# A change to a kernel

A Trainium2 kernel in raw Bass. Each change is traced through the code before it is run; then its result is given, and at the end why.

## The inputs

From the reference program:

~~~python
D_MODEL = 2048
BATCH = 1
SEQ = 256
DEPTH = 1
N_MEM = 256
NSA_HEADS = 16
NSA_GROUPS = 2
NSA_HPG = NSA_HEADS // NSA_GROUPS
NSA_HEAD_DIM = 128
CMP_BLOCK = 32
CMP_STRIDE = 16
CMP_HIDDEN = 256
SLC_BLOCK = 64
SLC_TOPK = 16
WINDOW = 512
Q_BLOCK = 128
SLC_Q_BLOCK = 64
FORCED_SCORE = 1e4
MLA_HEADS = 16
MLA_NOPE = 128
MLA_ROPE = 64
MLA_V = 128
MLA_KV_RANK = 512
ROPE_THETA = 10000.0
REL_BUCKETS = 32
REL_MAX_EXACT = 16
REL_MAX_DIST = 4096
MEM_HEADS = 4
MEM_HEAD_DIM = 128
PEER_HEADS = 8
PEER_N_KEYS = 128
PEER_N_EXPERTS = PEER_N_KEYS * PEER_N_KEYS
PEER_QUERY_DIM = 256
PEER_HALF = PEER_QUERY_DIM // 2
PEER_TOPK = 16
PEER_CHUNK = 128
N_BRANCHES = 2
ALPHA = (2.0 * DEPTH) ** 0.25
BETA = (8.0 * DEPTH) ** -0.25
NEG_INF = -1e30
LN_EPS = 1e-5
RMS_EPS = 1e-6
NSA_Q_COLS = NSA_HEADS * NSA_HEAD_DIM
NSA_KV_COLS = NSA_GROUPS * NSA_HEAD_DIM
NSA_GATE_COLS = 3 * NSA_HEADS
MLA_Q_COLS = MLA_HEADS * (MLA_NOPE + MLA_ROPE)
MLA_KV_COLS = MLA_KV_RANK + MLA_ROPE
~~~

The reference program's inputs, by name, type and shape:

~~~text
x: float32 [1, 256, 2048]
mem: float32 [1, 256, 2048]
rel_bias: float32 [32, 16]
w_in: float32 [1, 2048, 11376]
cmp_k_pe: float32 [1, 32, 128]
cmp_k_w1: float32 [1, 4096, 256]
cmp_k_w2: float32 [1, 256, 128]
cmp_v_pe: float32 [1, 32, 128]
cmp_v_w1: float32 [1, 4096, 256]
cmp_v_w2: float32 [1, 256, 128]
mla_kv_norm: float32 [1, 512]
mla_w_uk: float32 [1, 512, 2048]
mla_w_uv: float32 [1, 512, 2048]
w_branch_nsa: float32 [1, 2048, 2048]
w_branch_mla: float32 [1, 2048, 2048]
w_mix_out: float32 [1, 2048, 2048]
ln_mix_g: float32 [1, 2048]
ln_mix_b: float32 [1, 2048]
mem_w_q: float32 [1, 2048, 512]
mem_w_k: float32 [1, 2048, 512]
mem_w_v: float32 [1, 2048, 512]
mem_w_o: float32 [1, 512, 2048]
ln_mem_g: float32 [1, 2048]
ln_mem_b: float32 [1, 2048]
peer_w_query: float32 [1, 2048, 2048]
peer_sub_keys: float32 [1, 2, 128, 128]
peer_u: float32 [1, 16384, 2048]
peer_v: float32 [1, 16384, 2048]
ln_ffn_g: float32 [1, 2048]
ln_ffn_b: float32 [1, 2048]
~~~

## The kernel

This version passes the check below. Parts that the changes do not touch are left out, as marked.

~~~python
import math
from contextlib import ExitStack
import numpy as np
import concourse.bass as bass
from concourse import mybir
from concourse.alu_op_type import AluOpType as ALU
F32 = mybir.dt.float32
F32R = mybir.dt.float32r
U32 = mybir.dt.uint32
ACT = mybir.ActivationFunctionType
AX = mybir.AxisListType
P = 128
D = 2048
T = 256
TT = T // P
HEADS = 16
HD = 128
BUCKETS = 32
MAX_EXACT = 16
MAX_DIST = 4096
CMP_BLOCK, CMP_STRIDE, CMP_HID = 32, 16, 256
N_CMP = (T - CMP_BLOCK) // CMP_STRIDE + 1
NOPE, ROPE, KV_RANK = 128, 64, 512
MEM_HEADS = 4
PEER_HEADS, N_KEYS, TOPK = 8, 128, 16
# ... lines 26 to 31 left out
UNIT = 1024
RING = 4
AHEAD = 3
BAND = 16
# ... lines 36 to 39 left out
GROUP = 8
GROUPS = T // GROUP
CHUNKS = ([("kv", 8, 1, 1)] * 3 + [("small", 2, 1, 1), ("w1", 8, 1, 0), ("w1", 8, 1, 0), ("ckv", 8, 1, 1)]
          + [("q", 8, 1, 1)] * 4 + [("nope", 8, 1, 1)] * 4 + [("rope", 8, 1, 1)] * 2
          + [("uk", 2, 1, 1)] * 4 + [("uv", 2, 1, 1)] * 4 + [("mg0", 8, 1, 0)] * 4
          + [("nb", 8, 0, 1)] * 4 + [("mg1", 8, 1, 0)] * 4 + [("mb", 8, 0, 1)] * 4
          + [("mix", 8, 0, 1)] * 4 + [("mk", 8, 1, 1), ("mv", 8, 1, 1), ("mq", 8, 1, 1)]
          + [("mo", 2, 0, 1)] * 4 + [("pq", 8, 1, 1)] * 4)
# ... lines 48 to 54 stand in the diff
         + [("uk", 1, 1), ("step", 1, 1), ("step", 1, 1)]
         + [("step", 1, 1)] * 8 + [("y", 1, 1)] * 4 + [("mk", 1, 1)] + [("x1", 1, 1)] * 4 + [("mq", 1, 1)]
         + [("mem", 1, 1)] * 2 + [("x2", 1, 1)] * 4 + [("pq", 1, 1), ("keys", 1, 1)] * 4)
def sums(flags):
# ... lines 59 to 64 left out
ACC_ACT = sums([a for _, _, a, _ in CHUNKS])
# ... lines 66 to 68 left out
CHUNK = {}
# ... lines 70 to 72 left out
V_FIRST = [FIRST_UNIT[i] for i, (name, _, _, _) in enumerate(CHUNKS) if name == "v"]
TURN = {}
for i, (name, _, _) in enumerate(TURNS):
    TURN.setdefault(name, []).append(i)
class At:
    def __init__(self, first, step=0, reg=None, times=1):
        self.first, self.step, self.reg, self.times = first, step, reg, times
    def __add__(self, k):
        return At(self.first + k, self.step, self.reg, self.times)
    def value(self, scale=1, plus=0):
        base = self.first * scale + plus
        return base if self.reg is None else self.reg * (self.step * scale) + base
    def of(self, table):
        if self.reg is None:
            return table[self.first]
        each = table[self.first + self.step] - table[self.first] if self.times > 1 else 0
        for r in range(self.times):
            assert table[self.first + r * self.step] == table[self.first] + r * each
        return self.reg * each + table[self.first] if each else table[self.first]
def bias_constants():
# ... lines 93 to 98 left out
    hot = np.zeros((BUCKETS + 1, 512), np.float32)
    hot[bucket, np.arange(512)] = dist >= 0
    hot[BUCKETS] = dist < 0
    return hot, hot[:, 511 - 1 - np.arange(512)] * (np.arange(512) <= 510)
def constants():
    hot, hot_down = bias_constants()
# ... lines 105 to 117 left out
def layer_kernel(nc, a, out):
    ctx = ExitStack()
    with ctx:
        def sb(name, shape, dt=F32):
            return ctx.enter_context(nc.sbuf_tensor("t_" + name, shape, dt))
        def overlay(name, kb, *groups):
            got = []
            for group in groups:
                with ExitStack() as own:
                    got.append([own.enter_context(nc.sbuf_tensor("t_" + n, s, dt)) for n, s, dt in group])
            ctx.enter_context(nc.sbuf_tensor("place_" + name, [P, int(kb * 256)], F32))
            return got
        def sem(name):
            return ctx.enter_context(nc.semaphore(name))
        raw = sb("raw", [P, RING, UNIT])
        w_hi = sb("w_hi", [P, RING, UNIT], F32R)
        w_lo = sb("w_lo", [P, RING, UNIT], F32R)
        sa_hi = sb("sa_hi", [P, 16, T], F32R)
        sa_lo = sb("sa_lo", [P, 16, T], F32R)
        (sb_hi, sb_lo), (rope_tmp, _, rope_in, qpe_nat), (mla_k, mla_v), (act_a, act_b) = overlay(
            "sb", 32, [("sb_hi", [P, 16, T], F32R), ("sb_lo", [P, 16, T], F32R)],
            [("rope_tmp", [P, 2, 512], F32), ("rope_pad", [P, 3072], F32), ("rope_in", [P, 2, TT, 512], F32),
             ("qpe_nat", [P, TT, HEADS, ROPE], F32)],
            [("mla_k", [P, HEADS, T], F32), ("mla_v", [P, TT, D], F32)],
            [("act_a", [P, BAND, T], F32), ("act_b", [P, BAND, T], F32)])
        (xt_raw,), (nsa_q,), (res,) = overlay(
            "a", 16, [("xt_raw", [P, 16, T], F32)], [("nsa_q", [P, HEADS, T], F32)], [("res", [P, TT, D], F32)])
        (flat_hi, flat_lo), (mla_q,), (x_nat,), (mem_p, mem_pt), (key_s,), (g_even,) = overlay(
            "b", 16,
            [("flat_hi", [P, 2, CMP_BLOCK, 2 * N_CMP], F32R), ("flat_lo", [P, 2, CMP_BLOCK, 2 * N_CMP], F32R)],
            [("mla_q", [P, HEADS, T], F32)], [("x_nat", [P, TT, D], F32)],
# ... lines 149 to 158 stand in the diff
            [("act_c", [P, BAND, T], F32)])
        (cmp_t, flat, _, nsa_k, nsa_v), (mla_qpe,), (_, stage_qn, stage_qpe), (y,), (ln_g, ln_b), (cand, one_hot), (hot_a, hot_b), (g_odd,) = overlay(
            "d", 16,
            [("cmp_t", [P, 4, T], F32), ("flat", [P, CMP_BLOCK, 2 * N_CMP], F32), ("cmp_pad", [P, 64], F32),
             ("nsa_k", [P, 2, 2, T], F32), ("nsa_v", [P, TT, 2, 2 * HD], F32)],
# ... lines 164 to 196 left out
        ident = sb("ident", [P, P])
# ... lines 198 to 208 left out
        g_in = [g_even, g_odd]
        acc = [[ctx.enter_context(nc.psum_tensor(f"acc{c}{t}", [P, 512], F32)) for t in range(TT)] for c in range(2)]
        turn = [ctx.enter_context(nc.psum_tensor(f"turn{b}", [P, 512], F32)) for b in range(2)]
        score = [ctx.enter_context(nc.psum_tensor(f"score{b}", [P, 512], F32)) for b in range(2)]
        peer_acc = [[acc[0][t], acc[1][t], turn[t], score[t]] for t in range(TT)]
        g_dram = nc.dram_tensor("gates_by_group", (GROUPS, P, N_KEYS * GROUP), F32, kind="Internal").ap()
# ... lines 215 to 221 left out
        act_emptied = sem("act_emptied")
        dve_emptied = sem("dve_emptied")
        turned = sem("turned")
        turn_act = sem("turn_act")
        turn_dve = sem("turn_dve")
        fill_hi = sem("fill_hi")
        fill_lo = sem("fill_lo")
# ... lines 229 to 234 left out
        out_act = sem("out_act")
# ... lines 236 to 262 left out
        g_out = [sem(f"g_out{k}") for k in range(2)]
        g_loaded = [sem(f"g_loaded{k}") for k in range(2)]
# ... lines 265 to 270 left out
        def at_least(eng, semaphore, value):
            if isinstance(value, int) and value <= 0:
                return
            eng.wait_ge(semaphore, value)
# ... lines 275 to 293 left out
        def unit_of(name, k=0, step=0, reg=None, times=1):
            c = CHUNK[name] + k
            return At(FIRST_UNIT[c], FIRST_UNIT[c + step] - FIRST_UNIT[c] if step else 0, reg, times)
        def chunk_of(name, k=0, step=0, reg=None, times=1):
            return At(CHUNK[name] + k, step, reg, times)
        def turn_of(name, k=0):
            return At(TURN[name][k])
# ... lines 301 to 330 left out
        def _(pe):
            def empty_banks(c):
                if c.first >= 2:
                    at_least(pe, act_emptied, (c + -2).of(ACC_ACT))
                    at_least(pe, dve_emptied, (c + -2).of(ACC_DVE))
            def units(u, c, first, n, hi, lo, slices, cut=512):
                per = UNIT // cut
                for m in range(first, first + n):
                    slot = (u.first + m) % RING
                    pe.wait_ge(lo_ready, (u + (m + 1)).value())
                    for j in range(per):
                        k = m * per + j
                        for t in range(TT):
                            x_hi, x_lo = hi[:, k, t * P:(t + 1) * P], lo[:, k, t * P:(t + 1) * P]
                            w = slice(j * cut, (j + 1) * cut)
                            dst = acc[c.first % 2][t][:, 0:cut]
                            pe.matmul(dst, x_hi, w_hi[:, slot, w], start=k == 0, stop=False)
                            pe.matmul(dst, x_hi, w_lo[:, slot, w], start=False, stop=False)
                            mm = pe.matmul(dst, x_lo, w_hi[:, slot, w], start=False, stop=k == slices - 1)
                    mm.then_inc(used, 1)
# ... lines 351 to 353 left out
            def free_turn(j):
                if j.first >= 1:
                    at_least(pe, turn_act, (j + -1).of(TURN_ACT))
                    at_least(pe, turn_dve, (j + -1).of(TURN_DVE))
            def turn_blocks(j, block_of, blocks=4):
                free_turn(j)
                for b in range(blocks):
                    for t in range(TT):
                        x = (b % 2) * T + t * P
                        mm = pe.transpose(turn[b // 2][:, x:x + P], block_of(b, t), ident[:, :])
                mm.then_inc(turned, 1)
            def turn_nat(j, c, blocks=4):
                at_least(pe, act_emptied, c.of(ACC_ACT))
                at_least(pe, dve_emptied, c.of(ACC_DVE))
                turn_blocks(j, lambda b, t: nat[:, t, b * P:(b + 1) * P], blocks)
# ... lines 369 to 375 stand in the diff
                            w = (t + 1) * P
                            dst = score[b][:, t * P:t * P + w]
                            pair = n.reg * (n.step * 2) + (2 * (n.first - 16) + b)
                            keys = mla_k[:, bass.ds(pair, 1), 0:w].rearrange("p a k -> p (a k)")
                            pe.matmul(dst, stage_qn[:, par, b, t * P:(t + 1) * P], keys, start=True, stop=False)
                            mm = pe.matmul(dst, stage_qpe[:, par, t * P:(t + 1) * P], kpe_t[:, b, 0:w],
                                           start=False, stop=True)
                    else:
                        for t in range(TT):
                            w = (t + 1) * P
                            mm = pe.matmul(score[b][:, t * P:t * P + w], stage_q[:, par, t * P:(t + 1) * P],
                                           nsa_k[:, b, g, 0:w], start=True, stop=True)
                if g is not None:
                    for t in range(TT):
                        mm = pe.matmul(score[1][:, 384 + 16 * t:384 + 16 * t + N_CMP],
# ... lines 391 to 399 stand in the diff
                    if g is not None:
                        mm = pe.transpose(turn[b][0:N_CMP, 384:512], probs_c[:, b, 0:N_CMP], ident[:, :])
                mm.then_inc(turned, 1)
            def step_mix(n, j, g):
                at_least(pe, turn_act, j.of(TURN_ACT))
                at_least(pe, turn_dve, j.of(TURN_DVE))
# ... lines 406 to 420 stand in the diff
            pe.matmul(score[0][0:HEADS, :], rel[:, :], hot[:, 512:1024], start=True, stop=True)
            for t in range(TT):
                for m in range(N_CMP):
                    x, at = 224 + P * t - CMP_STRIDE * m, (t * N_CMP + m) * HEADS
                    mm = pe.matmul(score[1][:, at:at + HEADS], hot[:, x:x + P], rel[:, :], start=True, stop=True)
            mm.then_inc(bias_ps, 1)
            for k in range(3):
                c, u = chunk_of("kv", k), unit_of("kv", k)
                if k == 0:
                    for m in range(4):
                        pe.wait_ge(fill_lo, m + 1)
# ... lines 432 to 438 left out
            empty_banks(c)
            units(u, c, 0, 2, sa_hi, sa_lo, 16, cut=P)
            turn_nat(turn_of("kv_k", 1), c + -1, 2)
            for kv in range(2):
# ... lines 443 to 460 stand in the diff
                        turn_blocks(turn_of("kpe"), lambda b, t: kpe_nat[:, t, b * P:(b + 1) * P], 2)
# ... lines 462 to 469 stand in the diff
                for h in range(2):
# ... lines 471 to 477 stand in the diff
                    empty_banks(c)
# ... lines 479 to 511 stand in the diff
                if k == 0:
                    pe.wait_ge(roped, 1)
                turn_blocks(turn_of("qpe", k), lambda b, t: qpe_nat[:, t, 8 * k + 2 * b:8 * k + 2 * b + 2, :]
                            .rearrange("p a d -> p (a d)"))
            step_scores(At(12), 1)
            pe.wait_ge(turn_dve, TURN_DVE[TURN["ckv"][0]])
            latent("uk", 0)
            step_turn(At(12), turn_of("step", 12), 1)
# ... lines 520 to 525 stand in the diff
            turn_nat(turn_of("uk", 1), chunk_of("uk", 1))
            step_turn(At(13), turn_of("step", 13), 1)
# ... lines 528 to 533 stand in the diff
            turn_nat(turn_of("uk", 3), chunk_of("uk", 3))
            step_turn(At(14), turn_of("step", 14), 1)
            latent("uv", 1)
            step_mix(At(14), turn_of("step", 14), 1)
            step_scores(At(15), 1)
            latent("uv", 2)
            step_turn(At(15), turn_of("step", 15), 1)
            latent("uv", 3)
            step_mix(At(15), turn_of("step", 15), 1)
# ... lines 543 to 564 stand in the diff
                c, u = chunk_of("mb", 0, 2, i, 2), unit_of("mb", 0, 2, i, 2)
                whole(u, c, sb_hi, sb_lo)
                c, u = chunk_of("mb", 1, 2, i, 2), unit_of("mb", 1, 2, i, 2)
                empty_banks(c)
# ... lines 569 to 576 left out
            for m in range(4):
                pe.wait_ge(fill_lo, 13 + m)
# ... lines 579 to 593 left out
            pe.wait_ge(turn_act, TURN_ACT[TURN["mq"][0]])
            pe.wait_ge(turn_dve, TURN_DVE[TURN["mq"][0]])
            mem_banks = score + acc[(CHUNK["mq"] + 1) % 2]
            for s in range(2):
                for h in range(2 * s, 2 * s + 2):
                    for t in range(TT):
                        mm = pe.matmul(mem_banks[h][:, t * T:(t + 1) * T], mem_q[:, h, t * P:(t + 1) * P],
                                       mem_k[:, h, :], start=True, stop=True)
                mm.then_inc(scored, 1)
            for s in range(2):
                pe.wait_ge(scaled, 25 + s)
                free_turn(turn_of("mem", s))
                for b in range(2):
                    for t in range(TT):
                        for x in range(2):
                            mm = pe.transpose(turn[b][:, x * T + t * P:x * T + (t + 1) * P],
                                              mem_p[:, 2 * s + b, t, x * P:(x + 1) * P], ident[:, :])
                mm.then_inc(turned, 1)
            for s in range(2):
                at_least(pe, turn_act, TURN_ACT[TURN["mem"][s]])
                at_least(pe, turn_dve, TURN_DVE[TURN["mem"][s]])
                for b in range(2):
                    h = 2 * s + b
                    for x in range(2):
                        mm = pe.matmul(score[s][:, b * T:(b + 1) * T], mem_v[:, x, h * HD:(h + 1) * HD],
                                       mem_pt[:, h, x, :], start=x == 0, stop=x == 1)
                mm.then_inc(mixed, 1)
# ... lines 621 to 626 left out
            def key_scores(k):
                j = turn_of("keys", k)
                free_turn(j)
                for t in range(TT):
                    for b in range(4):
                        mm = pe.matmul(turn[t][:, b * N_KEYS:(b + 1) * N_KEYS], q_t[:, b, t * P:(t + 1) * P],
                                       keys_t[:, b % 2, :], start=True, stop=True)
                mm.then_inc(turned, 1)
            def expert_units(u, k, first, n):
                for m in range(first, first + n):
                    slot = (u.first + m) % RING
                    pe.wait_ge(lo_ready, (u + (m + 1)).value())
                    for j in range(8):
# ... lines 640 to 644 left out
                        mm = pe.matmul(dst, w_lo[:, slot, w], sa_hi[:, d, :], start=False, stop=d == 15)
                    mm.then_inc(used, 1)
# ... lines 647 to 650 left out
            def spread(g, slot):
                pe.wait_ge(hot_up, (g + 1).value())
                pe.wait_ge(g_staged, (g + 1).value())
                for j in range(GROUP):
                    mm = pe.matmul(turn[j // 4][:, j % 4 * P:(j % 4 + 1) * P], hot_a[:, slot, j, :], hot_b[:, slot, j, :],
                                   start=True, stop=True)
                mm.then_inc(g_made, 1)
# ... lines 658 to 667 left out
            def add_slice(u, k, first):
                for m in range(2):
                    slot = (u.first + m) % RING
                    pe.wait_ge(lo_ready, (u + (m + 1)).value())
                    for j in range(2):
                        v = slice(j * 512, (j + 1) * 512)
                        for t in range(TT):
# ... lines 675 to 678 left out
                            mm = pe.matmul(dst, lo, w_hi[:, slot, v], start=False, stop=True, skip_group_check=True)
                    mm.then_inc(used, 1)
# ... lines 681 to 704 left out
            for t in range(TT):
                pe.wait_ge(chosen, t + 1)
                for x in range(3):
                    mm = pe.transpose(acc[0][t][:, x * P:(x + 1) * P], choice[:, t, x, :], ident[:, :])
                mm.then_inc(turned, 1)
# ... lines 710 to 712 left out
            for r, (b0, bands) in enumerate(ROUNDS):
# ... lines 714 to 718 left out
                pe.wait_ge(gelued, (b0 + bands) * BAND)
                pe.wait_ge(g_staged, GROUPS + 1)
# ... lines 721 to 729 left out
        def _(act):
            chain = Chain(act, act_chain)
            copy = ACT.Copy
            def split(u, n):
                for m in range(n):
                    at = u + m
                    slot = at.first % RING
                    rounds = At(at.first // RING, at.step // RING, at.reg, at.times)
                    act.wait_ge(raw_in[slot], rounds.value(16, 16))
                    if at.first >= RING:
                        act.wait_ge(used, (at + (1 - RING)).value())
                    act.activation(w_hi[:, slot, :], raw[:, slot, :], copy).then_inc(hi_ready, 1)
            def chunk_done(u, n=8):
                act.wait_ge(used, (u + n).value())
            def empty(c, dst, scale=1.0, cols=slice(0, 512)):
                act.activation(dst, acc[c.first % 2][0][:, cols], copy, scale=scale).then_inc(act_emptied, 1)
            def take_turn(j, dst):
                act.wait_ge(turned, (j + 1).value())
                act.activation(dst, turn[0][:, :], copy).then_inc(turn_act, 1)
            def two(ap):
                return ap.rearrange("p a t -> p (a t)")
            def take_split(j, hi, scale=1.0):
                act.wait_ge(turned, (j + 1).value())
                act.activation(two(hi[:, 0:2, :]), turn[0][:, :], copy, scale=scale)
                act.activation(two(hi[:, 2:4, :]), turn[1][:, :], copy, scale=scale).then_inc(turn_act, 1)
            def fill(hi, src):
                for k in range(4):
                    act.activation(hi[:, 4 * k:4 * k + 4, :], src[:, 4 * k:4 * k + 4, :], copy).then_inc(fill_hi, 1)
# ... lines 758 to 769 left out
            def step_take(j, nsa):
                act.wait_ge(turned, (j + 1).value())
                ins = act.activation(probs_t[:, 0, :], turn[0][:, 0:384], copy)
                if nsa:
                    ins = act.activation(probs_ct[:, 0:P], turn[0][0:N_CMP, 384:512], copy)
# ... lines 775 to 781 stand in the diff
                else:
                    dst = nsa_q[:, bass.ds(n.value(), 1), :].rearrange("p a t -> p (a t)")
                step_out(n, dst, T)
            for dst, src in const_loads:
                act.dma_start(dst, src).then_inc(const_in, 16)
            for k in range(4):
                act.wait_ge(xt_in[k], 16)
                act.activation(sa_hi[:, 4 * k:4 * k + 4, :], xt_raw[:, 4 * k:4 * k + 4, :], copy).then_inc(fill_hi, 1)
# ... lines 790 to 793 left out
            act.activation(bias_row[:, :], score[0][0:HEADS, :], copy).then_inc(bias_row_up, 1)
            act.activation(bias_c[:, :, :, :].rearrange("p t n h -> p (t n h)"), score[1][:, 0:TT * N_CMP * HEADS],
                           copy).then_inc(out_act, 1)
# ... lines 797 to 813 left out
            act.wait_ge(dve_emptied, ACC_DVE[CHUNK["small"]])
            act.wait_ge(act_emptied, ACC_ACT[CHUNK["small"]])
            act.activation(gates[:, :, :, :].rearrange("p t b h -> p t (b h)"), small[:, :, ROPE:ROPE + 3 * HEADS],
                           ACT.Tanh, scale=0.5).then_inc(small_done, 1)
            for kv in range(2):
                u, c = unit_of("w1", kv), chunk_of("w1", kv)
                split(u + AHEAD, 5)
                if kv == 0:
# ... lines 822 to 835 stand in the diff
            ins.then_inc(rms_act, 1)
            act.wait_ge(rms_dve, 1)
            act.activation(rms[:, :], mean_sq[:, :], ACT.Sqrt).then_inc(rms_act, 1)
# ... lines 839 to 841 left out
            act.wait_ge(turned, j.first + 1)
# ... lines 843 to 845 left out
            ins.then_inc(turn_act, 1)
            with act.Fori(0, 2) as i:
                for k in range(2):
# ... lines 849 to 852 left out
                    if k == 0:
                        take_turn(At(TURN["q"][0], 2, i, 2), two(nsa_q[:, bass.ds(i * 8, 2), :]))
                    else:
# ... lines 856 to 867 stand in the diff
                    step_chunk(u, At(2 * k, 4, i, 2), At(TURN["step"][0] + 3 * k, 6, i, 2), True, nsa_out)
                    chunk_done(u)
                    empty(c, nat[:, 0, :], scale=MLA_SCALE)
                    take_turn(At(TURN["nope"][0] + 3 * k, 6, i, 2), two(mla_q[:, bass.ds(i * 8 + 4 * k, 2), :]))
# ... lines 872 to 919 left out
            def merge_gates(c, u, reg, k):
# ... lines 921 to 924 left out
                ins.then_inc(act_emptied, 1)
# ... lines 926 to 937 left out
            act.wait_ge(used, FIRST_UNIT[CHUNK["mg1"]])
            fill(sb_hi, mla_q)
            act.wait_ge(dve_emptied, ACC_DVE[CHUNK["nb"] + 3])
# ... lines 941 to 959 left out
            def normalise(t, cols):
                act.activation(res[:, t, cols], res[:, t, cols], ACT.Identity, scale=ln_inv[:, t:t + 1],
                               bias=ln_shift[:, t:t + 1]).then_inc(ln_act, 1)
# ... lines 963 to 984 left out
            for s in range(2):
                act.wait_ge(maxed, 25 + s)
                for h in range(2 * s, 2 * s + 2):
                    for t in range(TT):
                        k = 2 * h + t
                        ins = act.activation(mem_p[:, h, t, :], mem_banks[h][:, t * T:(t + 1) * T], ACT.Exp,
                                             bias=stats[:, 8 + k:9 + k], accum_out=stats[:, 16 + k:17 + k])
                ins.then_inc(exped, 1)
            for s in range(2):
                act.wait_ge(turned, TURN["mem"][s] + 1)
                act.activation(mem_pt[:, 2 * s, :, :].rearrange("p x t -> p (x t)"), turn[0][:, :], copy
                               ).then_inc(turn_act, 1)
            for s in range(2):
                act.wait_ge(mixed, 25 + s)
                act.activation(two(mo_hi[:, 2 * s:2 * s + 2, :]), score[s][:, :], copy).then_inc(out_act, 1)
# ... lines 1000 to 1006 left out
            for k in range(4):
# ... lines 1008 to 1012 left out
                act.wait_ge(turned, TURN["keys"][k] + 1)
                act.activation(key_s[:, 0, 4 * k:4 * k + 4, :].rearrange("p b n -> p (b n)"), turn[0][:, :], copy
                               ).then_inc(turn_act, 1)
# ... lines 1016 to 1036 left out
            for t in range(TT):
                act.wait_ge(turned, len(TURNS) + t + 1)
# ... lines 1039 to 1041 left out
            def spread_pair(s, u, g):
                for k in range(2):
                    for m in range(2):
# ... lines 1045 to 1047 left out
                        if group.first >= 2 or group.reg is not None:
                            act.wait_ge(g_out[m], At(group.first // 2, group.step // 2, group.reg).value(16))
# ... lines 1050 to 1056 left out
                        act.dma_start(dst, g_stage[:, m, :, :].rearrange("p e t -> p (e t)")).then_inc(g_out[m], 16)
# ... lines 1058 to 1061 left out
            def round_gates(b, p):
# ... lines 1063 to 1065 left out
                act.activation(gate_hi[:, half:half + 2, :], acts[b % ROUND][:, s, :], copy).then_inc(gate_up, 1)
# ... lines 1067 to 1071 left out
            for r, (b0, bands) in enumerate(ROUNDS):
# ... lines 1073 to 1076 left out
                for b in range(b0, b0 + bands):
                    u, last = V_FIRST[b], b == b0 + bands - 1
# ... lines 1079 to 1091 left out
        def _(dve):
            chain = Chain(dve, dve_chain)
            def rest(u, n):
                for m in range(n):
                    at = u + m
                    slot = at.first % RING
                    dve.wait_ge(hi_ready, (at + 1).value())
                    dve.tensor_tensor(w_lo[:, slot, :], raw[:, slot, :], w_hi[:, slot, :].bitcast(F32),
                                      ALU.subtract).then_inc(lo_ready, 1)
# ... lines 1101 to 1109 left out
            def take_turn(j, dst):
                dve.wait_ge(turned, (j + 1).value())
                dve.tensor_copy(dst, turn[1][:, :]).then_inc(turn_dve, 1)
            def two(ap):
                return ap.rearrange("p a t -> p (a t)")
            def take_rest(j, lo, hi, scale=1.0):
                dve.wait_ge(turn_act, j.of(TURN_ACT))
# ... lines 1117 to 1121 left out
            def fill(lo, hi, src, done, k0=0):
                for k in range(4):
                    dve.wait_ge(fill_hi, done + k + 1)
                    q = slice(4 * k, 4 * k + 4)
                    dve.tensor_tensor(lo[:, q, :], src[:, q, :], hi[:, q, :].bitcast(F32), ALU.subtract
                                      ).then_inc(fill_lo, 1)
# ... lines 1128 to 1167 left out
            def step_take(j, nsa):
                dve.wait_ge(turned, (j + 1).value())
                ins = dve.tensor_copy(probs_t[:, 1, :], turn[1][:, 0:384])
                if nsa:
                    ins = dve.tensor_copy(probs_ct[:, P:T], turn[1][0:N_CMP, 384:512])
                ins.then_inc(turn_dve, 1)
            def step_chunk(u, n, j, nsa):
                for half in range(2):
# ... lines 1176 to 1183 stand in the diff
                dve.tensor_tensor(sa_lo[:, q, :], xt_raw[:, q, :], sa_hi[:, q, :].bitcast(F32), ALU.subtract
                                  ).then_inc(fill_lo, 1)
                if k < AHEAD:
                    rest(At(k), 1)
# ... lines 1188 to 1198 left out
            for k in range(3):
# ... lines 1200 to 1202 left out
                if k == 0:
                    empty(c, nat[:, 1, :])
                    take_turn(turn_of("kv"), two(cmp_t[:, 2:4, :]))
                    dve.wait_ge(turn_act, TURN_ACT[TURN["kv"][0]])
                    dve.wait_ge(turn_dve, TURN_DVE[TURN["kv"][0]])
# ... lines 1208 to 1215 left out
            dve.wait_ge(turned, TURN["kv_k"][1] + 1)
            empty(c, small[:, 1, :], cols=slice(0, P))
            chain.link(dve.memset(kpe_nat, 0.0))
            dve.wait_ge(act_emptied, ACC_ACT[CHUNK["small"]])
            dve.wait_ge(dve_emptied, ACC_DVE[CHUNK["small"]])
# ... lines 1221 to 1233 left out
            g_all = gates[:, :, :, :].rearrange("p t b h -> p (t b h)")
            dve.tensor_scalar(g_all, g_all, 0.5, 0.5, ALU.mult, ALU.add).then_inc(gates_done, 1)
            blocks(1)
# ... lines 1237 to 1246 stand in the diff
            dve.reciprocal(rms_inv[:, :], rms[:, :]).then_inc(rms_dve, 1)
            dve.wait_ge(rms_dve, 2)
            empty(c, nat[:, 1, :], scale=rms_inv[:, 1:2])
            j = turn_of("ckv")
            dve.wait_ge(turn_act, j.of(TURN_ACT))
# ... lines 1252 to 1280 left out
            dve.wait_ge(act_emptied, ACC_ACT[CHUNK["rope"] + 1])
            dve.wait_ge(dve_emptied, ACC_DVE[CHUNK["rope"] + 1])
# ... lines 1283 to 1388 left out
            dve.wait_ge(dve_emptied, ACC_DVE[CHUNK["mix"] + 3])
# ... lines 1390 to 1448 left out
            for s in range(2):
                dve.wait_ge(turned, TURN["mem"][s] + 1)
                dve.tensor_copy(mem_pt[:, 2 * s + 1, :, :].rearrange("p x t -> p (x t)"), turn[1][:, :]
                                ).then_inc(turn_dve, 1)
            for s in range(2):
                dve.wait_ge(out_act, 26 + s)
# ... lines 1455 to 1464 left out
            dve.wait_ge(dve_emptied, ACC_DVE[CHUNK["mo"] + 3])
# ... lines 1466 to 1471 left out
            for k in range(4):
# ... lines 1473 to 1477 left out
                dve.wait_ge(turned, TURN["keys"][k] + 1)
                dve.tensor_copy(key_s[:, 1, 4 * k:4 * k + 4, :].rearrange("p b n -> p (b n)"), turn[1][:, :]
                                ).then_inc(turn_dve, 1)
            dve.wait_ge(turn_act, TURN_ACT[-1])
# ... lines 1482 to 1500 left out
            def choose(t):
# ... lines 1502 to 1527 left out
                for x in range(2):
                    for h in (0, 4):
                        hot = one_hot[:, TOPK * h:TOPK * (h + 4), :]
# ... lines 1531 to 1581 left out
            def pair_b(u, n, b, p):
                rest(u + AHEAD, 1)
                if b is not None:
                    gate(b, p)
                rest(u + (AHEAD + 1), n - 2)
                if b is not None:
# ... lines 1588 to 1600 stand in the diff
                    u, last = V_FIRST[b], b == b0 + bands - 1
                    with dve.Fori(0, BAND // 4 - 1) as i:
                        for par in range(2):
# ... lines 1604 to 1610 stand in the diff
                for c in reversed(range(4)):
                    for t in range(TT):
                        cols = slice(c * 512, (c + 1) * 512)
# ... lines 1614 to 1625 left out
        def _(pool):
# ... lines 1627 to 1629 left out
            pool.wait_ge(turn_act, TURN_ACT[TURN["w2"][0]])
            pool.wait_ge(turn_dve, TURN_DVE[TURN["w2"][0]])
            pool.wait_ge(out_act, 1)
# ... lines 1633 to 1650 left out
            def stage_mla(n):
                pool.wait_ge(mixed, (n + -1).value())
                par = n.first % 2
# ... lines 1654 to 1658 left out
                pool.tensor_copy(stage_v[:, par, :, :], mla_v[:, :, cols]).then_inc(staged, 1)
            pool.wait_ge(bias_in, 16)
            pool.wait_ge(gates_done, 1)
            pool.wait_ge(turn_act, TURN_ACT[TURN["q"][0]])
# ... lines 1663 to 1665 left out
            pool.wait_ge(turn_act, TURN_ACT[TURN["q"][2]])
# ... lines 1667 to 1670 left out
            pool.wait_ge(turn_act, TURN_ACT[TURN["q"][3]])
# ... lines 1672 to 1676 left out
            pool.wait_ge(turn_act, TURN_ACT[TURN["uk"][3]])
            pool.wait_ge(turn_dve, TURN_DVE[TURN["uk"][3]])
            pool.wait_ge(act_emptied, ACC_ACT[CHUNK["uv"] + 3])
            pool.wait_ge(dve_emptied, ACC_DVE[CHUNK["uv"] + 3])
# ... lines 1681 to 1683 left out
            pool.wait_ge(fill_lo, 12)
            for t in range(TT):
                pool.dma_start(x_nat[:, t, :], a["x"][0, t * P:(t + 1) * P, :]).then_inc(x_in, 16)
            pool.wait_ge(dve_emptied, ACC_DVE[CHUNK["mb"] + 3])
            pool.dma_start(mem_raw[:, :, :], a["memt"]).then_inc(mem_in, 16)
            def load_params(name, gain, shift):
                for dst, what in ((gain, "g"), (shift, "b")):
                    pool.dma_start(dst[:, :], a[f"ln_{name}_{what}"].partition_broadcast(P)).then_inc(ln_params, 16)
            load_params("mix", ln_g, ln_b)
            pool.dma_start(keys_t[:, :, :], a["keys_t"]).then_inc(keys_in, 16)
# ... lines 1694 to 1708 stand in the diff
    return w.reshape(k // (slices * P), slices, P, n).transpose(0, 2, 1, 3).reshape(-1, P, UNIT)
def weight_stream(i):
    w_in = i["w_in"][0]
    off_kv, off_gate = D, D + 6 * 2 * HD
# ... lines 1713 to 1716 left out
    half = ROPE // 2
# ... lines 1718 to 1734 left out
    for b0, n in ROUNDS:
# ... lines 1736 to 1762 left out
~~~

## The check

Each version is built for the chip and then run in the instruction-level simulator with its race detector on. The run must end, and the outputs must be finite and agree with the reference within bounds. A version can fail by a data race, a semaphore race, a deadlock, NaN or inf, wrong values, a read of memory that it has not written, or a refusal by the build. The simulator fills memory that was never written with NaN and refuses most reads of bytes that still belong to an earlier tile.

## Change 1, to the kernel above

~~~diff
--- before.py
+++ after.py
@@ -48,7 +48,7 @@
 for _, n in ROUNDS:
     CHUNKS += [("u", 2 * BAND, 0, 0)] * n + [("v", 2 * BAND, 0, 0)] * n
 UNITS = sum(n for _, n, _, _ in CHUNKS)
-TURNS = ([("kv", 1, 1), ("kv_k", 1, 0), ("kv_k", 1, 0), ("kpe", 1, 0), ("w2", 1, 1), ("ckv", 1, 1)]
+TURNS = ([("kv", 1, 1), ("kv_k", 1, 0), ("kv_k", 1, 0), ("kpe", 1, 0), ("hid", 1, 0), ("w2", 1, 1), ("ckv", 1, 1)]
          + [("q", 1, 1)] * 4 + [("step", 1, 1)] * 2 + ([("nope", 1, 1)] + [("step", 1, 1)] * 2) * 3
          + [("nope", 1, 1)] + [("step", 1, 1)] * 2 + [("step", 1, 1)] * 2
          + [("step", 1, 1), ("uk", 1, 1), ("qpe", 1, 1), ("uk", 1, 1), ("step", 1, 1), ("qpe", 1, 1), ("uk", 1, 1)]
@@ -149,10 +149,11 @@
             [("mem_p", [P, MEM_HEADS, TT, T], F32), ("mem_pt", [P, MEM_HEADS, TT, T], F32)],
             [("key_s", [P, TT, 16, N_KEYS], F32)],
             [("g_even", [P, GROUPS, BAND, GROUP], F32)])
-        (w2, pe_t, hot, rel, bias_row, hid), (bias,), (mg,), (mem_raw,), (mem_k, mem_v, mem_q, q_t), (act_c,) = overlay(
+        (w2, pe_t, hot, rel, bias_row, hid, hid_nat), (bias,), (mg,), (mem_raw,), (mem_k, mem_v, mem_q, q_t), (act_c,) = overlay(
             "c", 16,
             [("w2", [P, 2, 2, HD], F32), ("pe_t", [P, 2, CMP_BLOCK], F32), ("hot", [BUCKETS + 1, 1024], F32),
-             ("rel", [BUCKETS + 1, HEADS], F32), ("bias_row", [HEADS, 512], F32), ("hid", [P, 2, 2, 2 * N_CMP], F32)],
+             ("rel", [BUCKETS + 1, HEADS], F32), ("bias_row", [HEADS, 512], F32), ("hid", [P, 2, 2, 2 * N_CMP], F32),
+             ("hid_nat", [2 * N_CMP, 2, CMP_HID], F32)],
             [("bias", [P, HEADS, T], F32)], [("mg", [P, TT, D], F32)], [("mem_raw", [P, 16, T], F32)],
             [("mem_k", [P, MEM_HEADS, T], F32), ("mem_v", [P, TT, 512], F32), ("mem_q", [P, MEM_HEADS, T], F32),
              ("q_t", [P, 4, T], F32)],
@@ -369,7 +370,6 @@
             def step_scores(n, g):
                 par = n.first % 2
                 pe.wait_ge(staged, (n + 1).value())
-                pe.wait_ge(out_act, (n + 1).value())
                 for b in range(2):
                     if g is None:
                         for t in range(TT):
@@ -391,9 +391,12 @@
                                        stage_q[:, par, t * P:(t + 1) * P], kc_t[:, g * N_CMP:(g + 1) * N_CMP],
                                        start=True, stop=True)
                 mm.then_inc(scored, 1)
+            def output_taken(n):
+                pe.wait_ge(out_act, (n + 1).value())
             def step_turn(n, j, g):
                 pe.wait_ge(scaled, (n + 1).value())
                 free_turn(j)
+                output_taken(n)
                 for b in range(2):
                     for x in range(3):
                         mm = pe.transpose(turn[b][:, x * P:(x + 1) * P], probs[:, b, x * P:(x + 1) * P], ident[:, :])
@@ -406,15 +409,15 @@
                 par = n.first % 2
                 for b in range(2):
                     if g is None:
-                        dst, v = score[0][:, b * T:(b + 1) * T], stage_v[:, par, :, b * HD:(b + 1) * HD]
+                        dst, v = turn[0][:, b * T:(b + 1) * T], stage_v[:, par, :, b * HD:(b + 1) * HD]
                     else:
-                        dst, v = score[0][:, 0:T], nsa_v[:, :, b, g * HD:(g + 1) * HD]
+                        dst, v = turn[0][:, 0:T], nsa_v[:, :, b, g * HD:(g + 1) * HD]
                     pe.matmul(dst, v[:, 0, :], probs_t[:, b, 0:T], start=g is None or b == 0, stop=False,
                               skip_group_check=True)
                     mm = pe.matmul(dst[:, P:T], v[:, 1, :], probs_t[:, b, T:T + P], start=False, stop=g is None,
                                    skip_group_check=True)
                 if g is not None:
-                    mm = pe.matmul(score[0][:, 0:T], v_c[:, g, :], probs_ct[:, :], start=False, stop=True,
+                    mm = pe.matmul(turn[0][:, 0:T], v_c[:, g, :], probs_ct[:, :], start=False, stop=True,
                                    skip_group_check=True)
                 mm.then_inc(mixed, 1)
             pe.wait_ge(const_in, consts_there)
@@ -443,18 +446,16 @@
                 c, u = chunk_of("w1", kv), unit_of("w1", kv)
                 empty_banks(c)
                 pe.wait_ge(flat_h, kv + 1)
+                dst = acc[c.first % 2][0][0:2 * N_CMP, 0:CMP_HID]
                 for m in range(8):
                     slot = (u.first + m) % RING
                     pe.wait_ge(lo_ready, u.first + m + 1)
                     for j in range(4):
-                        pos = 4 * m + j
-                        for h in range(2):
-                            w = slice(j * CMP_HID + h * P, j * CMP_HID + (h + 1) * P)
-                            dst = acc[c.first % 2][h][:, 0:2 * N_CMP]
-                            pe.matmul(dst, w_hi[:, slot, w], flat_hi[:, kv, pos, :], start=pos == 0, stop=False)
-                            pe.matmul(dst, w_hi[:, slot, w], flat_lo[:, kv, pos, :], start=False, stop=False)
-                            mm = pe.matmul(dst, w_lo[:, slot, w], flat_hi[:, kv, pos, :], start=False,
-                                           stop=pos == CMP_BLOCK - 1)
+                        pos, w = 4 * m + j, slice(j * CMP_HID, (j + 1) * CMP_HID)
+                        pe.matmul(dst, flat_hi[:, kv, pos, :], w_hi[:, slot, w], start=pos == 0, stop=False)
+                        pe.matmul(dst, flat_hi[:, kv, pos, :], w_lo[:, slot, w], start=False, stop=False)
+                        mm = pe.matmul(dst, flat_lo[:, kv, pos, :], w_hi[:, slot, w], start=False,
+                                       stop=pos == CMP_BLOCK - 1)
                     mm.then_inc(used, 1)
                     if kv == 0 and m == 3:
                         pe.wait_ge(kpe_done, 1)
@@ -462,8 +463,15 @@
             c, u = chunk_of("ckv"), unit_of("ckv")
             empty_banks(c)
             units(u, c, 0, 2, sa_hi, sa_lo, 16)
+            free_turn(turn_of("hid"))
+            at_least(pe, act_emptied, ACC_ACT[CHUNK["w1"] + 1])
+            for kv in range(2):
+                for h in range(2):
+                    mm = pe.transpose(turn[0][:, (2 * kv + h) * 2 * N_CMP:(2 * kv + h + 1) * 2 * N_CMP],
+                                      hid_nat[:, kv, h * P:(h + 1) * P], ident[0:2 * N_CMP, 0:2 * N_CMP])
+            mm.then_inc(turned, 1)
+            units(u, c, 2, 2, sa_hi, sa_lo, 16)
             free_turn(turn_of("w2"))
-            at_least(pe, act_emptied, ACC_ACT[CHUNK["w1"] + 1])
             for h in range(2):
                 pe.matmul(turn[0][:, 0:2 * N_CMP], w2[:, 0, h, :], hid[:, 0, h, :], start=h == 0, stop=h == 1)
             for g in range(2):
@@ -471,7 +479,7 @@
                     mm = pe.matmul(turn[1][0:N_CMP, g * HD:(g + 1) * HD], hid[:, 1, h, g * N_CMP:(g + 1) * N_CMP],
                                    w2[:, 1, h, :], start=h == 0, stop=h == 1)
             mm.then_inc(turned, 1)
-            units(u, c, 2, 6, sa_hi, sa_lo, 16)
+            units(u, c, 4, 4, sa_hi, sa_lo, 16)
             with pe.Fori(0, 2) as i:
                 for k in range(2):
                     c, u = chunk_of("q", k, 2, i, 2), unit_of("q", k, 2, i, 2)
@@ -479,33 +487,25 @@
                     units(u, c, 0, 2, sa_hi, sa_lo, 16)
                     turn_nat(At(TURN["ckv"][0] + k, 2, i, 2), c + -1)
                     units(u, c, 2, 6, sa_hi, sa_lo, 16)
-            def nope_chunk(c, u, j, n, g):
-                turn_nat(j, c + -1)
+            def two_steps(c, u, n, j, g, last=None):
                 for half in range(2):
                     step_scores(n + half, g)
                     if half == 0:
                         empty_banks(c)
-                    units(u, c, 4 * half, 2, sa_hi, sa_lo, 16)
-                    step_turn(n + half, j + (1 + half), g)
-                    units(u, c, 4 * half + 2, 1, sa_hi, sa_lo, 16)
-                    step_mix(n + half, j + (1 + half), g)
+                    units(u, c, 4 * half, 1, sa_hi, sa_lo, 16)
+                    if half == 0 and last is not None:
+                        output_taken(n)
+                        turn_nat(last, c + -1)
+                    units(u, c, 4 * half + 1, 2, sa_hi, sa_lo, 16)
+                    step_turn(n + half, j + half, g)
                     units(u, c, 4 * half + 3, 1, sa_hi, sa_lo, 16)
+                    step_mix(n + half, j + half, g)
             with pe.Fori(0, 2) as i:
                 for k in range(2):
-                    nope_chunk(chunk_of("nope", k, 2, i, 2), unit_of("nope", k, 2, i, 2),
-                               At(TURN["q"][3] + 3 * k, 6, i, 2), At(2 * k, 4, i, 2), 0)
-            nope_chunk(chunk_of("rope"), unit_of("rope"), turn_of("nope", 3), At(8), 1)
-            c, u = chunk_of("rope", 1), unit_of("rope", 1)
-            for half in range(2):
-                n, j = At(10 + half), turn_of("step", 10 + half)
-                step_scores(n, 1)
-                if half == 0:
-                    empty_banks(c)
-                units(u, c, 4 * half, 2, sa_hi, sa_lo, 16)
-                step_turn(n, j, 1)
-                units(u, c, 4 * half + 2, 1, sa_hi, sa_lo, 16)
-                step_mix(n, j, 1)
-                units(u, c, 4 * half + 3, 1, sa_hi, sa_lo, 16)
+                    j = At(TURN["q"][3] + 3 * k, 6, i, 2)
+                    two_steps(chunk_of("nope", k, 2, i, 2), unit_of("nope", k, 2, i, 2), At(2 * k, 4, i, 2), j + 1, 0, j)
+            two_steps(chunk_of("rope"), unit_of("rope"), At(8), turn_of("step", 8), 1, turn_of("nope", 3))
+            two_steps(chunk_of("rope", 1), unit_of("rope", 1), At(10), turn_of("step", 10), 1)
             def latent(name, k):
                 whole(unit_of(name, k), chunk_of(name, k), ckv_hi, ckv_lo, 2)
             def turn_qpe(k):
@@ -520,6 +520,7 @@
             latent("uk", 1)
             step_mix(At(12), turn_of("step", 12), 1)
             step_scores(At(13), 1)
+            output_taken(At(13))
             turn_nat(turn_of("uk"), chunk_of("uk"))
             turn_qpe(0)
             latent("uk", 2)
@@ -528,6 +529,7 @@
             turn_qpe(1)
             step_mix(At(13), turn_of("step", 13), 1)
             latent("uk", 3)
+            output_taken(At(14))
             turn_nat(turn_of("uk", 2), chunk_of("uk", 2))
             step_scores(At(14), 1)
             latent("uv", 0)
@@ -543,22 +545,19 @@
             with pe.Fori(0, 2) as i:
                 for k in range(2):
                     c, u = chunk_of("mg0", k, 2, i, 2), unit_of("mg0", k, 2, i, 2)
-                    for half in range(2):
-                        n, j = At(16 + 2 * k + half, 4, i, 2), At(TURN["step"][16] + 2 * k + half, 4, i, 2)
-                        step_scores(n, None)
-                        if half == 0:
-                            empty_banks(c)
-                        units(u, c, 4 * half, 2, sa_hi, sa_lo, 16)
-                        step_turn(n, j, None)
-                        units(u, c, 4 * half + 2, 1, sa_hi, sa_lo, 16)
-                        step_mix(n, j, None)
-                        units(u, c, 4 * half + 3, 1, sa_hi, sa_lo, 16)
+                    two_steps(c, u, At(16 + 2 * k, 4, i, 2), At(TURN["step"][16] + 2 * k, 4, i, 2), None)
+            output_taken(At(24))
             def plain_chunks(name, hi, lo):
                 with pe.Fori(0, 2) as i:
                     for k in range(2):
                         whole(unit_of(name, k, 2, i, 2), chunk_of(name, k, 2, i, 2), hi, lo)
-            pe.wait_ge(fill_lo, 8)
-            plain_chunks("nb", sb_hi, sb_lo)
+            for k in range(4):
+                u, c = unit_of("nb", k), chunk_of("nb", k)
+                empty_banks(c)
+                for m in range(4):
+                    if k == 0:
+                        pe.wait_ge(fill_lo, 5 + m)
+                    units(u, c, 2 * m, 2, sb_hi, sb_lo, 16)
             plain_chunks("mg1", sa_hi, sa_lo)
             pe.wait_ge(fill_lo, 12)
             with pe.Fori(0, 2) as i:
@@ -775,7 +774,7 @@
                 ins.then_inc(turn_act, 1)
             def step_out(n, dst, w):
                 act.wait_ge(mixed, (n + 1).value())
-                act.activation(dst, score[0][:, 0:w], copy).then_inc(out_act, 1)
+                act.activation(dst, turn[0][:, 0:w], copy).then_inc(out_act, 1)
             def nsa_out(n):
                 if n.reg is None:
                     dst = nsa_q[:, n.first, :]
@@ -822,14 +821,17 @@
                     take_turn(turn_of("kpe"), two(kpe_t[:, :, :]))
                 split(u + (AHEAD + 5), 3)
                 chunk_done(u)
-                act.activation(hid[:, kv, 0, :], acc[c.first % 2][0][:, 0:2 * N_CMP], ACT.Gelu_apprx_tanh)
-                act.activation(hid[:, kv, 1, :], acc[c.first % 2][1][:, 0:2 * N_CMP], ACT.Gelu_apprx_tanh
+                act.activation(hid_nat[:, kv, :], acc[c.first % 2][0][0:2 * N_CMP, 0:CMP_HID], ACT.Gelu_apprx_tanh
                                ).then_inc(act_emptied, 1)
             u, c = unit_of("ckv"), chunk_of("ckv")
-            split(u + AHEAD, 3)
+            split(u + AHEAD, 2)
+            act.wait_ge(turned, TURN["hid"][0] + 1)
+            act.activation(hid[:, :, :, :].rearrange("p k h n -> p (k h n)"), turn[0][:, 0:8 * N_CMP], copy
+                           ).then_inc(turn_act, 1)
+            split(u + (AHEAD + 2), 2)
             act.wait_ge(turned, TURN["w2"][0] + 1)
             act.activation(kc_t[:, :], turn[0][:, 0:2 * N_CMP], copy).then_inc(turn_act, 1)
-            split(u + (AHEAD + 3), 5)
+            split(u + (AHEAD + 4), 4)
             chunk_done(u)
             for t in range(TT):
                 ins = act.activation(nat[:, t, :], acc[c.first % 2][t][:, :], ACT.Square, accum_out=ss[:, t:t + 1])
@@ -856,12 +858,11 @@
                         take_turn(At(TURN["q"][1], 2, i, 2), two(nsa_q[:, bass.ds(i * 8 + 4, 2), :]))
             def step_chunk(u, n, j, nsa, out):
                 for half in range(2):
+                    split(u + (AHEAD + 4 * half), 1)
                     step_exp(n + half, nsa)
-                    split(u + (AHEAD + 4 * half), 1)
+                    split(u + (AHEAD + 1 + 4 * half), 3)
                     step_take(j + half, nsa)
-                    split(u + (AHEAD + 1 + 4 * half), 1)
                     out(n + half)
-                    split(u + (AHEAD + 2 + 4 * half), 2)
             with act.Fori(0, 2) as i:
                 for k in range(2):
                     c, u = chunk_of("nope", k, 2, i, 2), unit_of("nope", k, 2, i, 2)
@@ -1176,8 +1177,9 @@
                     step_max(n + half, nsa)
                     rest(u + (AHEAD + 4 * half), 1)
                     step_scale(n + half, nsa)
+                    rest(u + (AHEAD + 1 + 4 * half), 2)
                     step_take(j + half, nsa)
-                    rest(u + (AHEAD + 1 + 4 * half), 3)
+                    rest(u + (AHEAD + 3 + 4 * half), 1)
             for k in range(4):
                 dve.wait_ge(fill_hi, k + 1)
                 q = slice(4 * k, 4 * k + 4)
@@ -1237,10 +1239,10 @@
             for kv in range(2):
                 rest(unit_of("w1", kv) + AHEAD, 8)
             u, c = unit_of("ckv"), chunk_of("ckv")
-            rest(u + AHEAD, 3)
+            rest(u + AHEAD, 4)
             dve.wait_ge(turned, TURN["w2"][0] + 1)
             dve.tensor_copy(v_c[:, :, :].rearrange("p g d -> p (g d)"), turn[1][0:N_CMP, 0:2 * HD]).then_inc(turn_dve, 1)
-            rest(u + (AHEAD + 3), 5)
+            rest(u + (AHEAD + 4), 4)
             dve.wait_ge(rms_act, 1)
             dve.tensor_scalar(mean_sq[:, :], ss[:, :], 1.0 / KV_RANK, RMS_EPS, ALU.mult, ALU.add).then_inc(rms_dve, 1)
             dve.wait_ge(rms_act, 2)
@@ -1588,13 +1590,15 @@
                     gate_rests(b, p)
                 if n > 1:
                     rest(u + (AHEAD + n - 1), 1)
+            def loads(b):
+                return 16 * (b // 2 + 1 + (b % 2 == 0))
             for r, (b0, bands) in enumerate(ROUNDS):
                 if r:
                     for b in range(b0, b0 + bands):
                         with dve.Fori(0, BAND // 2) as i:
                             rest(At(U_FIRST[b] + AHEAD, 4, i, BAND // 2), 4)
                 dve.wait_ge(gelued, (b0 + bands) * BAND)
-                dve.wait_ge(g_loaded[b0 % 2], 16 * (b0 // 2 + 1))
+                dve.wait_ge(g_loaded[b0 % 2], loads(b0))
                 gate(b0, At(0))
                 gate_rests(b0, At(0))
                 for b in range(b0, b0 + bands):
@@ -1604,7 +1608,7 @@
                             pair_b(At(u + 4 * par, 8, i, 3), 4, b, At(par + 1, 2, i, 3))
                     pair_b(At(u + 2 * BAND - 8), 4, b, At(BAND // 2 - 1))
                     if not last:
-                        dve.wait_ge(g_loaded[(b + 1) % 2], 16 * ((b + 1) // 2 + 1))
+                        dve.wait_ge(g_loaded[(b + 1) % 2], loads(b + 1))
                     over = V_FIRST[b] + 2 * BAND + AHEAD - UNITS
                     pair_b(At(u + 2 * BAND - 4), 4 - max(over, 0), None if last else b + 1, At(0))
                 dve.wait_ge(used, V_FIRST[b0 + bands - 1] + 2 * BAND)
@@ -1694,15 +1698,21 @@
             pool.wait_ge(ln_out, 8)
             load_params("mem", ln_g, ln_b)
             for b in range(BANDS):
+                run = BAND * GROUP
+                def load(g0, g1):
+                    pool.dma_start(g_in[b % 2][:, g0:g1, :, :].rearrange("p g s t -> p g (s t)"),
+                                   bass.AP(g_dram.tensor, g0 * P * N_KEYS * GROUP + b * run,
+                                           [[N_KEYS * GROUP, P], [P * N_KEYS * GROUP, g1 - g0], [1, run]])
+                                   ).then_inc(g_loaded[b % 2], 16)
                 if b == 0:
-                    for k in range(2):
-                        pool.wait_ge(g_out[k], 16 * GROUPS // 2)
+                    for g0, g1 in ((0, GROUPS - 6), (GROUPS - 6, GROUPS)):
+                        for k in range(2):
+                            pool.wait_ge(g_out[k], 16 * g1 // 2)
+                        load(g0, g1)
+                    continue
                 if b >= 2:
                     pool.wait_ge(gated, (b - 1) * (BAND // 2))
-                run = BAND * GROUP
-                pool.dma_start(g_in[b % 2][:, :, :, :].rearrange("p g s t -> p g (s t)"),
-                               bass.AP(g_dram.tensor, b * run, [[N_KEYS * GROUP, P], [P * N_KEYS * GROUP, GROUPS], [1, run]])
-                               ).then_inc(g_loaded[b % 2], 16)
+                load(0, GROUPS)
             load_params("ffn", ln_g_last, ln_b_last)
 def units_of(w, slices=2):
     k, n = w.shape
~~~

### Trace

1. The hunks in order.
 - TURNS gains ("hid",1,0) before "w2".
 - Overlay "c" gains hid_nat [30,2,256].
 - step_scores loses its out_act wait. output_taken is added, and step_turn calls it.
 - step_mix writes turn[0] instead of score[0].
 - w1 matmuls swap operands into acc[..][0][0:30,0:256].
 - PE gets "hid" transposes into turn[0]. The ckv units split 2/2/4.
 - nope_chunk and its siblings become two_steps.
 - The latent section gains output_taken(13) and output_taken(14).
 - mg0 uses two_steps, then output_taken(24). nb is unrolled with fill_lo 5 to 8.
 - step_out reads turn[0]. ACT's w1, ckv and step_chunk orders change, and so do the DVE rests.
 - g_loaded thresholds become loads(b). Pool's band 0 load is split in two.

2. Turn numbering. kv 0, kv_k 1 and 2, kpe 3, hid 4, w2 5, ckv 6, q 7 to 10, steps 0 and 1 at 11 and 12, nope 13, steps at 14 and 15, and so on to nope 22. Steps 8 to 11 are turns 23 to 26. Then step 12 is 27, uk0 28, qpe0 29, uk1 30, step 13 is 31, qpe1 32, uk2 33, uk3 34, step 14 is 35, step 15 is 36. In the loop, `At(TURN["q"][3] + 3 * k, 6, i, 2)` gives 10, 13, 16, 19, and `j + 1` gives 11, 14, 17, 20. These match.

3. Overlay "c". Per partition: w2 2048, pe_t 256, hot 4096, rel 64, bias_row 2048, hid 480, hid_nat 2048, total 11040 of 16384 bytes. It fits.

4. The w1 hunk. The stationary operand flat_hi[:, kv, pos, :] is 128x30 and the moving operand is 128x256. The output is 30 partitions by 1 KiB, inside one bank. The three products are hi·hi, hi·lo and lo·hi, as before. ACT writes hid_nat (30 rows) and increments act_emptied. PE waits `ACC_ACT[CHUNK["w1"] + 1]` before transposing, so both kv rows are written. Four transposes put [128,30] blocks at columns 0, 30, 60, 90. ACT copies columns 0:120 (8*15) into hid, whose p k h n order agrees with (2*kv+h)*30. The w2 matmuls read hid after `free_turn(turn_of("w2"))`, which waits for turn 4's ACT count. That closes hid.

5. Can the ckv order stall? ACT splits u+3 and u+4, then waits for turn 4. PE needs units 0 and 1 only, which were split earlier. ACT then splits u+5 (used u+2, met) and u+6 (used u+3, met once PE runs unit 2, straight after the transposes). PE goes on to units 2 and 3, then w2. DVE's four rests follow hi_ready and precede its w2 take. Nothing circular appears.

6. Do the score banks still have protection? step_scores(n) comes after step_turn(n-1) on PE in every sequence, and that waits `scaled >= n`. The old wait also covered the first reads of score[1] by ACT (bias_c, out_act 1). For n=0, PE waits staged 1, and Pool executes `pool.wait_ge(out_act, 1)` before staging. The reading is ordered through Pool.

7. two_steps, first chunk. PE runs scores(0), empty_banks, unit 0, output_taken(0) (out_act 1, already there), turn 10 with free_turn, units 1 and 2, then step_turn(0), which waits scaled 1, turn 10 taken and out_act 1. Unit 3 and step_mix(0) follow. step_mix waits for turn 11's ACT and DVE counts, so turn[0] was read before the mix overwrites it. ACT's step_out makes out_act 2. step_turn(1) waits out_act 2 before rewriting turn[0]. ACT's split of u+6 needs used u+3, which unit 2 meets before step_turn. u+7 comes after out(n) and needs used u+4, so unit 3, issued before the mix, suffices. In the next chunk PE reaches the nope turn after unit 0, already split, so ACT's take there is served. This pattern holds up, including the last trip, where steps 22 and 23 are followed by output_taken(24), out_act 25.

8. The latent section, line by line, since turn[0] is now also the mix output. After step_turn(12) (turn 27): latent uk1, step_mix(12). No turn lies between. Then scores(13), output_taken(13), turn 28, turn_qpe(0) turn 29, latent uk2, turn 30, step_turn(13) turn 31. The next lines are:
 `turn_qpe(1)`
 `step_mix(At(13), turn_of("step", 13), 1)`
 So turn 32 is written into turn[0] and turn[1] between the turn and the mix of step 13. What does each wait for?

9. `turn_blocks(turn_of("qpe", k), ...)` runs free_turn(32), which waits turn_act >= TURN_ACT[31] and turn_dve likewise, meaning step 13's probabilities have been taken. It then transposes eight blocks over turn[0][:,0:512] and turn[1][:,0:512] and increments turned to 33.

10. step_mix(13) waits `at_least(pe, turn_act, j.of(TURN_ACT))` with j = 31, already satisfied by turn 32's free_turn. Turn 32's own take, TURNS ("qpe",1,1), would raise each count by one more, and PE does not wait for that. It immediately issues `pe.matmul(dst, v[:, 0, :], probs_t[:, b, 0:T], start=...)` with dst = turn[0][:,0:256].

11. Could something else order it? For turn 32 a consumer must read turn[0] columns 0:256 after turned 33; the exact lines of that consumer are left out. Its read is unblocked only by PE's increment for turn 32, and PE's next instructions contain no wait on the read's completion. The other wait, output_taken(14), stands after latent uk3, after the mix. probs_t and stage_v waits concern step 13 only. So the qpe read of turn[0] and the mix's write of turn[0] are unordered. Before the change the mix went to score[0] and this interleaving was harmless. The Trainium skill's PSUM page says that a TensorE write and another engine's read on one bank and quadrant at once raise a collision, and that the hardware does not arbitrate. The mix may also overwrite two qpe blocks, giving wrong queries as well.

12. Remaining latent places. uk2 (33) follows output_taken(14), after mix 13. uk3 (34) precedes step_turn(14), and only `latent("uv", 1)` lies before mix 14. Step 15 has only latent uv3 between its turn and its mix. No second case.

13. Gate loads. Band 0 issues g0:g1 of 0:26 and 26:32. The waits are g_out 208 then 256, 13 and 16 groups per parity. g_loaded[0] reaches 32, and loads(0)=16*(0+1+1)=32. loads(1)=16, loads(2)=48, loads(3)=32. These agree with the increments, and each wait takes the full sum.

14. nb unrolled waits fill_lo 5, 6, 7, 8 before units 0, 2, 4, 6, matching four slices per fill step. Nothing wrong.

15. Weighing. One fault stands: turn_qpe(1) sits between step_turn(13) and step_mix(13), and the mix now overwrites turn[0] with no wait for the qpe take. The missing order holds on every schedule, so a race detector should report it there, before any comparison of outputs. The forecast is a data race on the PSUM bank turn[0]. Wrong values would be the consequence if the detector let it by.

Verdict before the run: it fails with a data race (chance of passing: 5 in 100).

### Result

The version failed with a data race.

~~~text
PsumBankConflict: PSUM bank conflict (core 0): Activation READ(turn0) and the earlier PE WRITE(turn0) both use PSUM bank 4, partitions 0-31, and nothing orders them: the earlier instruction is PE instruction #2134 and engine Activation is only synchronized with PE instructions through #2130.
Prior Instruction I-2166 :  PE Matmult out=[dt.float32@turn0_set+128:[[512, 128], [1, 128]]] in=[dt.float32@t_probs_t_set+640:[[768, 128], [1, 128]], dt.float32@t_nsa_v_set+896:[[1024, 128], [1, 128]]] start_tensor_calc=False stop_tensor_calc=False tile_size=(128, 128) tile_position=(0, 0) 
Current Instruction I-8636 : ACT Activation wait:S[turned]>=33 out=[dt.float32@t_mla_qpe_set+1024:[[2048, 128], [1, 512]]] in=[dt.float32@turn0_set:[[512, 128], [1, 512]], 0, 1, 0] func=ActivationFunctionType.Copy  update:S[turn_act]++1
~~~

## Trying a fix

Steps 10 and 11 of the trace found it. The message's ACT read of `turn0` at `turned>=33` is turn 32's take into `mla_qpe`; PE #2134 is a product of `step_mix(At(13), ...)`. The mix needs turn 32's own `turn_act` count.

~~~diff
--- before.py
+++ after.py
@@ -528,4 +528,5 @@
             step_turn(At(13), turn_of("step", 13), 1)
             turn_qpe(1)
+            pe.wait_ge(turn_act, TURN_ACT[TURN["qpe"][1]])
             step_mix(At(13), turn_of("step", 13), 1)
             latent("uk", 3)
~~~

The new wait puts ACT's read of `turn[0]` before the mix; the mix leaves `turn[1]` alone. The message shows ACT synchronized only through #2130 at this take, so it stands before ACT's wait for mix 13, and the wait should not close a circle there. Left-out ACT lines could still hold the take behind `uk` 3, or `output_taken(At(14))` behind a later take; both would deadlock, but seem unlikely. Chance of passing: 85 in 100.

The patched version passed the check.

The run confirms that one wait, for turn 32's ACT count, removes the race and closes no circle; the patched version was not run on a chip. The patch cures the fault and keeps the whole change. It gives up the overlap of mix 13 with ACT's query take. The forecast's "seem unlikely" was a guess at left-out ACT lines; the run found no deadlock. A wait inside `turn_qpe` would order the same read, but it would hold the first call too; that was not tried, and the ACT lines that would show whether it closes a circle are left out.

## Why change 1 failed

The rule that decides the case is the Trainium skill's, on its PSUM page: a TensorE write and a ScalarE read of one bank and quadrant at the same time are not arbitrated and raise an error, so a semaphore has to part them. Before the change the mix wrote `score[0]`, another bank than the one the query take reads.

A chip could be harmed (not run): besides the collision, the mix could replace two of the query blocks before the copy.

The trace in hindsight. Steps 8 to 11 decided it, and they hold: another turn lies between step 13's turn and its mix, and the mix waits on the earlier of the two alone. The message shows the ACT consumer that step 11 had to infer because its lines are left out. That doubt is settled. Step 11 names `stage_v` wrongly: step 13 has a group, so its mix reads `nsa_v`, as the message shows; the race does not turn on it.

Step 6 rests partly on left-out lines, namely the staging that follows Pool's `out_act` wait and the score reads behind `scaled`. The trace named no second fault, and the patched version's pass shows none.

To carry over. When an output moves into a PSUM bank that other work uses in turn, list every use of that bank issued between the last wait and the new write, and check that the write is ordered after the latest reader, directly or through other waits, and not only after the step's own earlier one.
